# A change to a kernel

A Trainium2 kernel in Tile. Each change is traced through the code before it is run; then its result is given, and at the end why.

## The inputs

From the reference program:

~~~python
D_MODEL = 1024
BATCH = 1
SEQ = 2048
DEPTH = 1
N_META = 16
D_MIX = D_MODEL
GLA_HEADS = 4
GLA_DK = D_MIX // 4 // GLA_HEADS
GLA_DV = D_MIX // 2 // GLA_HEADS
GLA_RANK = 16
GLA_TAU = 16.0
GLA_CHUNK = 64
GLA_PAD = GLA_CHUNK - N_META
SWA_HEADS = 8
SWA_KV_HEADS = 2
SWA_GROUP = SWA_HEADS // SWA_KV_HEADS
SWA_HD = D_MIX // 2 // SWA_HEADS
SWA_WINDOW = 128
SWA_BLOCK = 128
ROPE_DIM = SWA_HD // 4
ROPE_THETA = 500000.0
D_FF = 4 * D_MODEL
EPS = 1e-5
IN_SIZES = (GLA_HEADS * GLA_DK,
            GLA_HEADS * GLA_DK,
            GLA_HEADS * GLA_DV,
            GLA_HEADS * GLA_DV,
            GLA_RANK,
            SWA_HEADS * SWA_HD,
            SWA_KV_HEADS * SWA_HD,
            SWA_KV_HEADS * SWA_HD)
D_IN = sum(IN_SIZES)
kernel_name = "hybrid_gla_swa_sink_meta_layer"
_drawn_inputs = setup_inputs
def setup_inputs(seed: int = 0) -> dict:
    key = jax.random.key(seed)
    ks = jax.random.split(key, 14)
    f32 = jnp.float32
    nrm = lambda k, shape, s: jax.random.normal(k, shape, f32) * s
    return {
        "x": nrm(ks[0], (BATCH, SEQ, D_MODEL), 1.0),
        "meta_tokens": nrm(ks[1], (N_META, D_MODEL), 1.0),
        "norm_mix_w": 1.0 + nrm(ks[2], (DEPTH, D_MODEL), 0.02),
        "w_in": nrm(ks[3], (DEPTH, D_MODEL, D_IN), D_MODEL ** -0.5),
        "w_gate_up": nrm(ks[4], (DEPTH, GLA_RANK, GLA_HEADS * GLA_DK), GLA_RANK ** -0.5),
        "b_gate": nrm(ks[5], (DEPTH, GLA_HEADS * GLA_DK), 0.1),
        "gla_norm_w": 1.0 + nrm(ks[6], (DEPTH, GLA_DV), 0.02),
        "sinks": nrm(ks[7], (DEPTH, SWA_HEADS), 1.0),
        "w_out": nrm(ks[8], (DEPTH, D_MIX, D_MODEL), D_MIX ** -0.5),
        "norm_ff_w": 1.0 + nrm(ks[9], (DEPTH, D_MODEL), 0.02),
        "w_ff1": nrm(ks[10], (DEPTH, D_MODEL, D_FF), D_MODEL ** -0.5),
        "w_ff2": nrm(ks[11], (DEPTH, D_FF, D_MODEL), D_FF ** -0.5),
        "final_norm_w": 1.0 + nrm(ks[12], (D_MODEL,), 0.02),
    }
def setup_inputs(seed=0):
    import zlib
    import numpy as np
    out = dict(_drawn_inputs(seed))
    spreads = {}
    factors = {'norm_mix_w': 3.112,
     'b_gate': 2.82,
     'gla_norm_w': 6.356,
     'sinks': 64.0,
     'norm_ff_w': 10.108,
     'final_norm_w': 8.265}
    for name, (base, spread) in spreads.items():
        noise = np.random.default_rng([zlib.crc32(name.encode()), seed]).standard_normal(out[name].shape)
        drawn = base * np.exp(spread * noise) if base else spread * noise
        out[name] = __import__('jax').numpy.asarray(drawn.astype(out[name].dtype))
    for name, factor in factors.items():
        out[name] = (out[name] * factor).astype(out[name].dtype)
    return out
~~~

## The kernel

This version passes the check below. Parts that the changes do not touch are left out, as marked.

~~~python
# ... lines 1 to 4 stand in the diff
from concourse import mybir
F32 = mybir.dt.float32
F32R = mybir.dt.float32r
U8 = mybir.dt.uint8
U32 = mybir.dt.uint32
AF = mybir.ActivationFunctionType
ALU = mybir.AluOpType
PSUM = bass.MemoryType.PSUM
DRAM = bass.MemoryType.DRAM
P = 128
D = 1024
L = 2048
KT = 8
NM = 16
NB = 512
TB = L // NB
# ... lines 21 to 24 left out
VH = 328
LEVELS = (64, 32, 16, 8, 4, 2, 1)
JOINT = 24
PLAIN = 32 - JOINT
GROUPS = [list(range(0, 8))] + ([list(range(8, PLAIN))] if PLAIN > 8 else [])
HALF_WAY = 3
# ... lines 31 to 36 stand in the diff
    def __init__(self, tc, a, out):
        self.tc, self.nc, self.a, self.out = tc, tc.nc, a, out
    def consts(self, cp):
# ... lines 40 to 42 left out
        self.nmix, self.nff, self.nfin = t[:, 0:8], t[:, 8:16], t[:, 16:24]
        self.sinks, self.hsel, self.gn, self.hmask = t[:, 24:32], t[:, 32:34], t[:, 34:35], t[:, 35:39]
        self.ones = cp.tile([P, P], F32, name="ones", tag="ones")
        nc.vector.memset(self.ones, 1.0)
# ... lines 47 to 50 left out
        ps = self.px.tile([P, NB], F32, name="warm", tag="sx")
        for _ in range(n):
# ... lines 53 to 74 left out
    def sumsq_add(self, src, acc, kt, n=NB, parts=P, fast=False):
        nc = self.nc
        if kt == 0:
            nc.scalar.activation(acc, src, AF.Square)
            return
        s = self.np_.tile([P, NB], F32, name="sq", tag="sq", bufs=3)[:parts, :n]
        nc.scalar.activation(s, src, AF.Square)
        (nc.vector if fast else nc.gpsimd).tensor_tensor(acc, acc, s, ALU.add)
    def rstd_bc(self, acc, n=NB, last=None):
        nc = self.nc
        ps = self.px.tile([P, NB], F32, name="psn", tag="sx")[:, :n]
        nc.tensor.matmul(ps, lhsT=self.ones, rhs=acc, start=True, stop=last is None)
        if last is not None:
            nc.tensor.matmul(ps, lhsT=self.ones, rhs=last, start=False, stop=True)
        return self.rsqrt_of(ps, n)
    def rsqrt_of(self, ps, n=NB):
        rb = self.np_.tile([P, NB], F32, name="rb", tag="rb", bufs=3)[:, :n]
        self.normed = self.rsqrt(self.np_, ps, n, 1.0 / D, rb), self.exped
        return rb
# ... lines 94 to 96 left out
        ps = self.px.tile([P, NB], F32, name="psn", tag="sx")[:n, :m]
        for j, acc in enumerate(accs):
            nc.tensor.matmul(ps[:, j : j + 1], lhsT=acc, rhs=self.ones[:, :1], start=True, stop=True)
        self.rsqrt(self.np_, ps, m, 1.0 / D, out, parts=n)
    def split_w(self, src, n=1024, key=None):
        nc, wp = self.nc, self.wp
        raw = wp.tile([P, 1024], F32, name="raw", tag="raw")[:, :n]
# ... lines 104 to 107 left out
        wh = wp.tile([P, 1024], F32R, name="wh", tag="wh")[:, :n]
        wl = wp.tile([P, 1024], F32R, name="wl", tag="wl")[:, :n]
# ... lines 110 to 112 left out
        if key not in self.low_at:
            nc.vector.tensor_tensor(wl, raw, wh.bitcast(F32), ALU.subtract)
            if key:
                at = self.low_at[key] = len(self.low_at)
                nc.sync.dma_start(out=self.lows[at, :, :n], in_=wl.bitcast(F32))
        return wh, wl
    def unit(self, name, dt=F32R, pool=None):
        pool = pool or self.ap_
        return pool.tile([P, 1024], dt, name=name, tag=pool.name)
# ... lines 122 to 124 left out
    def halves(self, name, dt, keep=None):
        rest = []
        def half():
            if not rest:
                t = self.unit(name, dt)
                if keep is not None:
                    keep.append(t)
                rest.extend((t[:, :NB], t[:, NB:]))
            return rest.pop(0)
        return half
# ... lines 135 to 139 left out
    def mm3(self, ps, wh, wl, ah, al, first, last, skip=False):
        nc = self.nc
        nc.tensor.matmul(ps, lhsT=wh, rhs=ah, start=first, stop=False, skip_group_check=skip)
        nc.tensor.matmul(ps, lhsT=wl, rhs=ah, start=False, stop=False, skip_group_check=skip)
        nc.tensor.matmul(ps, lhsT=wh, rhs=al, start=False, stop=last, skip_group_check=skip)
    def product(self, w, act, nk=KT, k0=0, n=NB, pool=None):
        wh, wl = w
        pool, tag = pool or (self.pd, "d")
        ps = pool.tile([P, NB], F32, name="psd", tag=tag)[:, :n]
# ... lines 149 to 193 left out
    def in_prep(self, blk, between=()):
        nc, a = self.nc, self.a
        acc = self.np_.tile([P, NB], F32, name="acc", tag="acc", bufs=2)
# ... lines 197 to 211 left out
        ps = self.pd.tile([P, NB], F32, name="psd", tag="d")[:, :48]
# ... lines 213 to 224 left out
        st = sp.tile([P, NB], F32, name="st", tag="st", bufs=3)
# ... lines 226 to 246 left out
            pt = self.px.tile([P, NB], F32, name="psn", tag="sx")
# ... lines 248 to 254 left out
        u, accs, rb, ws, xs = [[], []], [], [], [], {}
# ... lines 256 to 264 left out
            t = wp.tile([P, 768], F32, name="raw", tag="w0", bufs=4)
# ... lines 266 to 269 left out
            h = wp.tile([P, 768], F32R, name="wh", tag="h0", bufs=5)[:, :n]
            l = wp.tile([P, 768], F32R, name="wl", tag="l0", bufs=5)[:, :n]
# ... lines 272 to 283 left out
                accs.append(self.np_.tile([P, NB], F32, name="acc", tag="acc", bufs=2))
# ... lines 285 to 289 left out
        raw = {}
# ... lines 291 to 297 left out
        raw[1, 1] = load_w(2, 4)
# ... lines 299 to 303 left out
        raw[1] = raw[1, 1]
# ... lines 305 to 342 left out
    def in_proj(self, hf, sp, pools=None):
        nc, a = self.nc, self.a
        u, rb, accs, cs = [], [], [], []
# ... lines 346 to 390 left out
                    st = sp.tile([P, NB], F32, name="st", tag="st", bufs=3)[:, :VH]
# ... lines 392 to 396 left out
        first, last = range(F_Q, F_Q + 3), range(NFEAT - 3, NFEAT)
# ... lines 398 to 495 left out
        for _ in cover:
            pass
        later = [lambda f=f, v=v: f(v) for f in (rest(7, "12"), fourth, rest(5, "11")) for v in range(2)]
# ... lines 499 to 516 left out
        wh, wl = (self.wp.tile([P, 1024], F32R, name=n, tag=n)[:, : 2 * VH] for n in ("wh", "wl"))
# ... lines 518 to 586 left out
        def store(tok, ch, ps, other=None):
            st = sp.tile([P, NB], F32, name="st", tag="st", bufs=3)[:, :VH]
            if other is None:
                nc.scalar.activation(st, ps, AF.Copy, scale=rt[:, tok : tok + 1])
            else:
                STT(st, ps, rt[:, tok : tok + 1], other, ALU.mult, ALU.add)
            nc.sync.dma_start(out=self.vals[tok, :, ch * VH : (ch + 1) * VH], in_=st)
        order = [(p, i) for p in (1, 2, 6, 7, 4, 5, 3) for i in range(2)]
        at = 2
        def ahead(n):
            nonlocal at
            while at < min(n, len(order)):
                prepare(*order[at])
                at += 1
# ... lines 601 to 604 left out
        one, two, three = {}, {}, {}
# ... lines 606 to 663 left out
        wh = self.wp.tile([P, 1024], F32R, name="wh", tag="wh")
        wl = self.wp.tile([P, 1024], F32R, name="wl", tag="wl")
# ... lines 666 to 680 left out
        lo, up = slice(0, NB), slice(NB, 1024)
# ... lines 682 to 773 left out
        lo, up = slice(0, 64), slice(64, P)
# ... lines 775 to 780 left out
        h1 = kr[up, 2, cols].bitcast(F32)
# ... lines 782 to 792 left out
        blk, j = b // 4, b % 4
# ... lines 794 to 804 left out
        lo, up = slice(0, 64), slice(64, P)
# ... lines 806 to 828 left out
        for _ in range(START):
# ... lines 830 to 885 left out
        st = sp.tile([P, 8, 4], F32, name="sst", tag="sst", bufs=2)
# ... lines 887 to 895 left out
        hs = slice(4 * kv, 4 * kv + 4)
# ... lines 897 to 954 left out
        lo, up = slice(0, 64), slice(64, P)
# ... lines 956 to 986 left out
        ps = self.pd.tile([P, NB], F32, name="lr", tag="d")
# ... lines 988 to 995 left out
        ps = self.gpsum("z")
# ... lines 997 to 1004 left out
        at, n = 0, 512
# ... lines 1006 to 1025 left out
        ps = self.gpsum("kT")
# ... lines 1027 to 1033 left out
        ps = self.gpsum("kv")
# ... lines 1035 to 1049 left out
        wh = gp.tile([P, 256], F32R, name="wgh", tag="kT", bufs=1)
# ... lines 1051 to 1054 left out
        front, last = self.gla_front(gp, self.gla_gates(0, gp)), L // 256 - 1
# ... lines 1056 to 1071 left out
        for _ in gates:
# ... lines 1073 to 1099 left out
        for _ in outs:
# ... lines 1101 to 1115 left out
        for _ in gates:
# ... lines 1117 to 1125 left out
        ps = self.gpsum("lv")
# ... lines 1127 to 1172 left out
        ps = self.pd.tile([P, NB], F32, name="dg", tag="d")
# ... lines 1174 to 1223 left out
    def gla_out(self, b, gp, AT, qB, kT, v, eB):
# ... lines 1225 to 1232 left out
        st = gp.tile([P, 2, 4], F32, name="gst", tag="gst")
# ... lines 1234 to 1247 left out
        ps = self.outer(kT, v, P)
# ... lines 1249 to 1259 left out
        rf = r.rearrange("p a b -> p (a b)")
# ... lines 1261 to 1272 left out
    def load_mix(self, blks, mx, pool=None):
        nc = self.nc
        for i, blk in enumerate(blks):
# ... lines 1276 to 1278 left out
                t = self.wp.tile([P, 1024], F32, name="mx", tag="raw")
# ... lines 1280 to 1288 left out
    def start_mix(self, blks, pool=None):
        mx = []
        return self.load_mix(blks, mx, pool), mx
    def out_proj(self, blk, mx, halloc, acc, after=None, ws=()):
        nc, a = self.nc, self.a
        hs = []
        for m in range(KT):
            w = ws[m] if m < len(ws) else self.split_w(a["wo"][m].rearrange("p k c -> p (k c)"), key=("wo", m))
            h = halloc()
            nc.sync.dma_start(out=h, in_=a["x"][blk, :, m, :])
            ps = yield from self.product(w, lambda k: mx[k])
            nc.vector.tensor_tensor(h, h, ps, ALU.add)
            self.sumsq_add(h, acc, m, fast=True)
            hs.append(h)
            if after:
                after(m, h)
            yield
        return hs
    def acc_tile(self):
        return self.np_.tile([P, NB], F32, name="acc", tag="acc", bufs=2)
    def trunk(self, blk, ahead_of, hid_unit, last):
        nc, a = self.nc, self.a
        ahead, mx = self.ahead or self.start_mix([blk])
        for _ in ahead:
            pass
        self.ahead = None
        acc = self.acc_tile()
        units = []
        def keep(m, h):
            nc.sync.dma_start(out=self.hmid[blk, :, m, :], in_=h)
        hs = yield from self.out_proj(blk, mx[0], self.halves("h", F32, units), acc, keep)
        f = []
        for m in range(KT):
            f.append(self.pair("f"))
# ... lines 1323 to 1336 stand in the diff
                self.rms.append(rb[0])
            r = self.np_.tile([P, NB], F32, name="fr", tag="sq", bufs=3)
            nc.vector.scalar_tensor_tensor(r, ps, 0.0, rb[0], ALU.max, ALU.mult)
            nc.scalar.activation(r, r, AF.Square)
            t = hid_unit(ff)
            h, l = t[:, :NB], t[:, NB:]
            nc.scalar.activation(h, r, AF.Copy)
            nc.vector.tensor_tensor(l, r, h.bitcast(F32), ALU.subtract)
            if last and ff in groups[0]:
                nc.sync.dma_start(out=self.held[ff], in_=t.bitcast(F32))
# ... lines 1347 to 1359 stand in the diff
            for m in range(KT):
                w = self.split_w(lambda t: self.w2_load(t, group, m), len(group) * P, ("w2", g, m))
                ps = yield from self.product(w, lambda k: hid[group[k]], len(group))
                nc.vector.tensor_tensor(hs[m], hs[m], ps, ALU.add)
                if g == len(groups) - 1:
                    if m % 2:
                        nc.sync.dma_start(out=self.hpart[blk, :, m - 1 : m + 1, :], in_=two(units[m // 2]))
                    if not last and m >= 2:
# ... lines 1368 to 1375 stand in the diff
        for g, group in enumerate(groups):
            until = group[-1] + 2 if g < len(groups) - 1 else group[-1] + 1
            while done < until:
                yield from up(done)
# ... lines 1380 to 1402 stand in the diff
        wl = self.wp.tile([P, 1024], F32R, name="wl", tag="wl")
        nc.scalar.activation(wh, src, AF.Copy)
        return (wh, wl), lambda: nc.vector.tensor_tensor(wl, src, wh.bitcast(F32), ALU.subtract)
    def w2_load(self, t, group, m):
        at = 0
        while at < len(group):
            k = group[at] % 8
            n = min(8 - k, len(group) - at)
            src = self.a["w2"][group[at] // 8, m, :, k : k + n, :].rearrange("p k c -> p (k c)")
# ... lines 1412 to 1429 stand in the diff
            self.nc.sync.dma_start(out=u.bitcast(F32), in_=self.held[len(hid)])
            hid.append((u[:, :NB], u[:, NB:]))
    def normed_tile(self, t, u, rb):
        for k in range(2):
            h = t[:, k * NB : (k + 1) * NB]
            m = 2 * u + k
            self.nc.vector.scalar_tensor_tensor(h, h, self.nff[:, m : m + 1], rb, ALU.mult, ALU.mult)
    def stage(self, blks, ax, hb, pq, spots):
        nc = self.nc
        ops = {n: [] for n in range(1, 8)}
        hu = [[], []]
        st = dict(blks=blks, ax=ax, hb=hb, pq=pq, ops=ops, hu=hu, rb=[])
        def op_hi(n, src):
            h, l = self.unit("oh", F32R, spots[n].pop(0)), self.unit("ol", F32R, spots[n].pop(0))
            nc.scalar.activation(h, src, AF.Copy)
            for c in (slice(0, NB), slice(NB, 1024)):
                ops[n].append((h[:, c], l[:, c]))
            return lambda: nc.vector.tensor_tensor(l, src, h.bitcast(F32), ALU.subtract)
        def normed(j, u):
            self.normed_tile(hu[j][u], u, st["rb"][j])
# ... lines 1450 to 1509 stand in the diff
            self.w2_load(raw, GROUPS[0], m)
        else:
            self.nc.sync.dma_start(out=raw, in_=self.a["wo"][m].rearrange("p k c -> p (k c)"))
    def cov_low(self, st, m):
        wl = st.setdefault("cov_wl", {})[m] = self.wp.tile([P, 1024], F32R, name="wl", tag="wl")
        if m > 1:
            at = self.low_at[("w2", 0, m) if st["tail"] else ("wo", m)]
            self.nc.sync.dma_start(out=wl.bitcast(F32), in_=self.lows[at])
        return wl
    def cov_split(self, st, m):
        nc = self.nc
        wh = self.wp.tile([P, 1024], F32R, name="wh", tag="wh")
        wl = st.get("cov_wl", {}).pop(m, None) or self.cov_low(st, m)
        st["cov_wl"].pop(m, None)
        raw = st["cov_raw"].pop(m)
        nc.scalar.activation(wh, raw, AF.Copy)
# ... lines 1526 to 1572 stand in the diff
        nc, a = self.nc, self.a
        tail, blks, ax, hb, pq = (st[n] for n in ("tail", "blks", "ax", "hb", "pq"))
        hu, rb, ops, op_hi, normed = (st[n] for n in ("hu", "rb", "ops", "op_hi", "normed"))
# ... lines 1576 to 1581 stand in the diff
        def raw_tile(name):
            return self.wp.tile([P, 1024], F32, name=name, tag="raw")
        def w_load(j, i):
# ... lines 1585 to 1588 left out
        def hi_a(j):
            w, W[j]["lo_a"] = w_hi(W[j]["r0"])
# ... lines 1591 to 1612 left out
        lows = {}
        def hi(n, u, src):
            lows[n, u] = op_hi(n, src)
        b11, b21, b12, b22 = hu[0][:2], hu[0][2:], hu[1][:2], hu[1][2:]
        t1 = [None, None]
# ... lines 1618 to 1620 left out
        def sum_2(u):
            TT(b11[u], b22[u], t1[u], ALU.subtract)
            hi(6, u, b11[u])
        def sum_3(u):
            TT(b12[u], b22[u], b12[u], ALU.subtract)
        def sum_4(u):
            TT(b21[u], b21[u], b11[u], ALU.subtract)
        add_up = lambda: (sums(0), sum_d(0))
        now = 0
        chain = [
            (1.23, 0, lambda: sum_1(0)),
            (1.23, 0, lambda: sum_2(0)),
            (1.23, 0, lambda: sum_1(1)),
            (1.23, 0, lambda: sum_2(1)),
            (1.23, 6, lambda: lows[6, 0]()),
            (1.23, 6, lambda: lows[6, 1]()),
            (0, 0, lambda: hi(5, 0, t1[0])),
            (1.23, 0, lambda: sum_3(0)),
            (1.23, 5, lambda: lows[5, 0]()),
            (0, 0, lambda: hi(5, 1, t1[1])),
            (1.23, 0, lambda: sum_3(1)),
            (1.23, 5, lambda: lows[5, 1]()),
            (1.23, 0, lambda: sum_4(0)),
            (1.23, 0, lambda: sum_4(1)),
            (0, 0, lambda: hi_a(0), 10),
            (1.23, 1, lambda: W[0]["lo_a"]()),
            (2.8, 0, add_up, 12),
            (0, 0, lambda: hi_b(0)),
            (1.23, 6, lambda: W[0]["lo_b"]()),
            (0, 0, lambda: hi(7, 0, b12[0]), 16),
            (0, 0, lambda: hi(7, 1, b12[1])),
            (0, 0, lambda: hi_c(0)),
            (1.23, 7, lambda: lows[7, 0]()),
            (1.23, 5, lambda: W[0]["lo_c"]()),
            (1.23, 7, lambda: lows[7, 1]()),
            (0, 0, lambda: hi_d(0), 17),
            (0, 0, lambda: hi(4, 0, b21[0])),
            (0.69, 8, lambda: W[0]["lo_d"]()),
            (0, 0, lambda: hi(4, 1, b21[1]), 18),
            (1.23, 4, lambda: lows[4, 0]()),
            (1.23, 4, lambda: lows[4, 1]()),
            (0, 0, lambda: hi(3, 0, b22[0]), 19),
            (0, 0, lambda: hi(3, 1, b22[1])),
# ... lines 1664 to 1677 stand in the diff
            budget += us
            while chain and budget >= chain[0][0] and (len(chain[0]) < 4 or now >= chain[0][3]):
                cost, _, fn = chain.pop(0)[:3]
                budget -= cost
                fn()
# ... lines 1683 to 1698 stand in the diff
            if i % 2 == 0:
                if i // 2 + 1 < 8:
                    self.cov_split(st, i // 2 + 1)
                if i // 2 + 2 < 8 and i // 2 + 2 not in st["cov_raw"]:
# ... lines 1703 to 1752 stand in the diff
                c = slice(k * P, (k + 1) * P)
                self.mm3(ps, wh[:, c], wl[:, c], h, l, first and k == 0, k == 3, True)
        def relu2(x):
            nc.scalar.activation(x, x, AF.Relu)
            nc.scalar.activation(x, x, AF.Square)
        def bank(i):
            pool, tag = ((self.pd, "d"), (pq, "q"))[i]
# ... lines 1760 to 1775 left out
        def close_2(o):
            TT(o["u2"], o["c11"], o["t5"], ALU.add)
            o["t4"], _ = self.pair("t4", F32)
            TT(o["t4"], o["s"], o["u2"], ALU.subtract)
        if tail:
            W2 = Second(self, ax, hb, pq, ((0, 1, 2, 3), (4, 5, 6)), 0, 0, hops, (self.hres[0], self.hres[1]))
            W2.add_last()
# ... lines 1783 to 1790 stand in the diff
            mids = old is not None and old["j"] < full
            for slot, (n, b) in enumerate(((1, "b0"), (6, "b1"), (2, "b0"), (5, "b2"), (7, "b1"), (4, "b3"), (3, "b2"))):
                if n in (5, 4):
                    o[b] = bank(n == 4)
                todo = plan[min(j, 1)][slot] if nxt else ""
# ... lines 1796 to 1798 left out
                if mids and slot == 2:
# ... lines 1800 to 1855 left out
                if slot == 5:
# ... lines 1857 to 1859 left out
                if "c" in todo:
                    hi_c(j + 1)
# ... lines 1862 to 1869 stand in the diff
        close_0(old)
        W2.prepare_lo(1)
        while later:
            later.pop(0)()
        if not tail:
            to_ops(old, ((1, "s"), (2, "c11")))
            W2.job(0, lambda: (close_1(old), to_ops(old, ((4, "t5"), (6, "t3")))), front=True)
# ... lines 1877 to 1886 stand in the diff
    def last_down(self, blks, hs, units, hid, ws, rest, pq):
        nc = self.nc
        pools = ((self.pd, "d"), (pq, "q"))
        def final(nb, c, acc, sq=None):
            n = c.stop - c.start
            rf = self.rstd_bc(acc[:, c], n, sq)
            yield
            for m in (0, 1, 4, 5):
                h = units[nb][m % 2][m // 4].rearrange("p (two c) -> p two c", two=2)[:, :, c]
                o = self.unit("o", F32).rearrange("p (k c) -> p k c", k=1024 // n)[:, :2, :]
# ... lines 1897 to 1900 left out
        for nb, c in [(0, slice(0, NB)), (1, slice(0, 256)), (1, slice(256, NB))]:
            n = c.stop - c.start
            tail = nb == 1 and c.stop == NB
# ... lines 1904 to 1939 left out
        for _ in todo:
            pass
    def drive(self, dense, until=lambda: False):
        for _ in dense:
            self.mix_stage()
            if until():
                return
    def mix_stage(self):
        for s in list(self.streams):
            if next(s, self) is self:
                self.streams.remove(s)
    def need_mix(self, n):
        while min(self.done_s, self.done_g) < n:
            self.mix_stage()
    def run(self):
        tc, nc = self.tc, self.nc
        nc.scalar.preload_act_table_set("natural_log_exp_and_others")
# ... lines 1957 to 1963 stand in the diff
        self.half_way = False
        with (
            tc.tile_pool(name="scratch", bufs=1, space=DRAM) as dr,
            tc.tile_pool(name="const", bufs=1) as cp,
            tc.tile_pool(name="norm", bufs=1) as self.np_,
            tc.tile_pool(name="wts", bufs=3) as self.wp,
            tc.tile_pool(name="acts", bufs=16) as self.ap_,
            contextlib.ExitStack() as rest,
            tc.tile_pool(name="pd", bufs=3, space=PSUM) as self.pd,
            tc.tile_pool(name="px", bufs=2, space=PSUM) as self.px,
        ):
            self.feat = dr.tile([TB, P, NFEAT, NB], F32, name="feat", tag="feat")
            self.vals = dr.tile([L // P, P, VC], F32, name="vals", tag="vals")
            self.mix = dr.tile([TB, P, KT, NB], F32, name="mix", tag="mix")
            self.hres = dr.tile([2, P, KT, NB], F32, name="hres", tag="hres")
            self.hops = dr.tile([7, 7, P, 2, NB], F32, name="hops", tag="hops")
            self.hops_j = dr.tile([JOINT // 4, 7, P, 2, NB], F32, name="hops_j", tag="hops_j")
            self.hmid = dr.tile([2, P, KT, NB], F32, name="hmid", tag="hmid")
            self.hpart = dr.tile([2, P, KT, NB], F32, name="hpart", tag="hpart")
# ... lines 1983 to 1989 stand in the diff
            sa = left.enter_context(tc.tile_pool(name="sa", bufs=1, side="right"))
            metas = contextlib.ExitStack()
            self.mp = metas.enter_context(tc.tile_pool(name="mp", bufs=1, side="right"))
            with (
                tc.tile_pool(name="w0", bufs=1) as w0,
                tc.tile_pool(name="pe", bufs=3, space=PSUM) as pe,
# ... lines 1996 to 1998 left out
            with (
                tc.tile_pool(name="tw", bufs=16) as self.tw,
                tc.tile_pool(name="vw", bufs=1) as self.vw,
                tc.tile_pool(name="pe", bufs=3, space=PSUM) as self.pe,
# ... lines 2003 to 2006 left out
            with (
                tc.tile_pool(name="pm", bufs=1, space=PSUM) as self.pm,
                tc.tile_pool(name="mixc", bufs=1) as mc,
                tc.tile_pool(name="swa", bufs=1) as sp,
                tc.tile_pool(name="gla", bufs=1) as gp,
            ):
# ... lines 2013 to 2023 left out
                hb = self.hb = rest.enter_context(tc.tile_pool(name="hb", bufs=5, side="right"))
                hid_unit = lambda ff: self.unit("hid", F32R, hb if ff % 9 < 5 else self.ap_)
                self.drive(self.trunk(0, lambda: self.start_mix([1]), hid_unit, False))
                last = self.trunk(1, None, lambda ff: self.unit("hid", F32R), True)
                self.drive(last, lambda: self.half_way)
                self.need_mix(16)
            with (
                tc.tile_pool(name="ax", bufs=16) as ax,
                tc.tile_pool(name="pq", bufs=3, space=PSUM) as pq,
            ):
# ... lines 2034 to 2040 stand in the diff
        (0, 0, False, "c21", ALU.add),
        (3, 3, False, "c21", ALU.add),
# ... lines 2043 to 2048 left out
    def __init__(self, lay, ax, hb, pq, groups, flip, k0, hops, srcs):
        self.lay, self.nc, self.a, self.ax, self.hb, self.pq = lay, lay.nc, lay.a, ax, hb, pq
        self.w_hi, self.k0, self.hops, self.srcs = lay.w_hi, k0 // 2, hops, srcs
# ... lines 2052 to 2054 left out
        for pairs in groups:
# ... lines 2056 to 2067 left out
        self.R, self.B, self.w, self.b, self.acc, self.low = {}, {}, {}, {}, {}, {}
# ... lines 2069 to 2083 left out
        for s in range(2, len(self.steps)):
            self.job(s - self.AHEAD, self.prepare, s)
        for u in range(2):
            self.job(3 * n, self.sum_acc, "f", "e", "f", u)
            self.job(3 * n + 1, self.sum_acc, "e", "e", "x", u)
        self.hid, self.ws, self.raw = [None] * 4, [None] * 8, {}
    def add_last(self):
        for k, at in enumerate((34, 36, 39, 40)):
            self.job(at - 4, self.load_hid, k)
            self.job(at, self.split_hid, k)
# ... lines 2094 to 2117 stand in the diff
    def load_r(self, kp, quad):
        t = self.R[kp, quad] = self.lay.unit("rw", F32, self.ax)
        k = 2 * (self.k0 + kp)
        src = self.a["w2q"][k : k + 2, :, quad * NB : (quad + 1) * NB]
        self.nc.sync.dma_start(out=two(t), in_=src.rearrange("k p c -> p k c"))
    def load_b(self, s):
        st = self.steps[s]
        t = self.B[s] = self.lay.unit("b", F32)
        self.nc.sync.dma_start(out=two(t), in_=self.hops[st["kp"], st["op"]])
    def load_acc(self, name, j, odd, pool=None):
        self.acc[name] = []
# ... lines 2129 to 2146 left out
        self.hid[k] = self.split(self.raw["h", k])
# ... lines 2148 to 2158 left out
    def sum_4(self, kp):
        self.combine(kp, 1, 1, 0, ALU.subtract)
# ... lines 2161 to 2163 left out
        st = self.steps[s]
# ... lines 2165 to 2176 left out
    def before(self, slot):
        if slot % 2 == 0:
            self.do(slot // 2)
        if slot == -4:
            self.prepare_hi(0)
        elif slot == -2:
            self.prepare_lo(0)
            self.prepare_hi(1)
    def do(self, at):
        for fn in self.jobs.pop(at, ()):
            fn()
    def run(self):
        lay, nc = self.lay, self.nc
        pools = ((lay.pd, "d"), (self.pq, "q"))
# ... lines 2191 to 2196 left out
        for s, st in enumerate(self.steps):
# ... lines 2198 to 2212 left out
        acc = self.acc
        tiles = {n: [acc[n][m // 2][:, (m % 2) * NB : (m % 2 + 1) * NB] for m in range(4)] for n in ("c11", "c21", "e", "f")}
        hs = [[None] * KT for _ in range(2)]
# ... lines 2216 to 2218 left out
        rest = [lambda: evict(*read)]
# ... lines 2220 to 2274 left out
    hs = np.zeros((P, 2), np.float32)
# ... lines 2276 to 2293 left out
~~~

## The check

Each version is built for the chip and then run in the instruction-level simulator with its race detector on. The run must end, and the outputs must be finite and agree with the reference within bounds. A version can fail by a data race, a semaphore race, a deadlock, NaN or inf, wrong values, a read of memory that it has not written, or a refusal by the build. The simulator fills memory that was never written with NaN and refuses most reads of bytes that still belong to an earlier tile. Tile gives a tile its slot at its first write; tiles of one tag take their slots in the order in which the code first writes them, while other ready work may be reordered; a deadlock over slots is found when the kernel is built. The race detector takes semaphore waits and drains, with what follows from them, as order. Queue order serves between TensorE's matmuls and transposes, except in the row-tile case below; on another engine it does not order a compute instruction's write after an earlier compute instruction's read, whatever the distance. It also counts as data races, when nothing orders them, two engines on one PSUM bank and 32-partition quadrant, reads included; two matmuls from different row tiles of one tiling mode into one bank and quadrant; and two Pool instructions in which different Q7 cores both read or both write the same 16 partitions, the cores being counted from each operand's start partition. A wait on an engine's compute instruction covers its earlier compute instructions. Most reads of SBUF or PSUM bytes last written under another tensor's name are refused, padding included.

## Change 1, to the kernel above

~~~diff
--- before.py
+++ after.py
@@ -1,4 +1,5 @@
 import contextlib
+import itertools
 import numpy as np
 import concourse.bass as bass
 import concourse.tile as tile
@@ -31,6 +32,8 @@
 F_SK, F_SQ, F_Q, F_K, F_R = 0, 1, 5, 7, 9
 NFEAT = 13
 START, PACE = 9, 9
+HU = ((12, 9), (10, 7), (7, 4), (5, 2))
+HELD = ((3, (1, 1, 0)), (2, (1, 1, 0)), (1, (1, 0)))[:]
 def two(t):
     return t.rearrange("p (k c) -> p k c", k=2)
 class Layer:
@@ -1323,14 +1326,14 @@
             self.split_scaled(hs[m], self.nff[:, m : m + 1], f[m])
         rb = []
         hid = {}
-        early = self.early_steps = self.early()
+        early = self.early() if last else None
         ws = []
         def weights(ff):
             return self.split_w(a["w1"][ff].rearrange("p k c -> p (k c)"), key=("w1", ff))
         def up(ff):
             w = ws.pop() if ws else weights(ff)
             ps = yield from self.product(w, lambda k: f[k])
-            if last and HALF_WAY - 2 < ff < PLAIN - 1:
+            if last and 0 < ff < PLAIN - 1:
                 ws.append(weights(ff + 1))
             if not rb:
                 rb.append(self.rstd_bc(acc))
@@ -1347,13 +1350,8 @@
             else:
                 hid[ff] = h, l
             if last:
-                self.half_way = ff >= HALF_WAY
-                if ff <= HALF_WAY:
+                for _ in range(8 // PLAIN):
                     next(early, None)
-                    next(early, None)
-                else:
-                    for _ in range(3):
-                        next(self.prefetch, None)
             yield
         def down(g):
             group = groups[g]
@@ -1368,8 +1366,6 @@
                         self.ahead = self.ahead or ahead_of()
                         for _ in range(2 if len(group) < 8 else 3):
                             next(self.ahead[0], None)
-                if last:
-                    next(self.prefetch, None)
                 yield
         groups = GROUPS
         done = 0
@@ -1380,23 +1376,10 @@
                 done += 1
             if g or not last:
                 yield from down(g)
-    def outputs(self, blk, tiles):
-        nc = self.nc
-        acc = self.acc_tile()
-        for m in range(KT):
-            self.sumsq_add(tiles[m], acc, m, fast=True)
-            if m % 2:
-                yield
-        rf = self.rstd_bc(acc)
-        yield
-        for m in range(KT + 1):
-            if m < KT:
-                h = tiles[m]
-                nc.vector.scalar_tensor_tensor(h, h, self.nfin[:, m : m + 1], rf, ALU.mult, ALU.mult)
-            if m:
-                nc.sync.dma_start(out=self.out[blk, :, m - 1, :], in_=tiles[m - 1])
-            if m % 2 == 0:
-                yield
+        if last:
+            for _ in early:
+                pass
+            yield from self.third()
     def w_hi(self, src):
         nc = self.nc
         wh = self.wp.tile([P, 1024], F32R, name="wh", tag="wh")
@@ -1412,18 +1395,33 @@
             self.nc.sync.dma_start(out=t[:, at * P : (at + n) * P], in_=src)
             at += n
     def early(self):
-        nc = self.nc
-        self.hu0, (self.mix2, self.mx2) = [], self.start_mix([2], lambda k: self.hb if k < 5 else self.ap_)
-        for u in range(4):
-            t = self.unit("hu", F32)
-            nc.sync.dma_start(out=two(t), in_=self.hmid[0, :, 2 * u : 2 * u + 2, :])
-            self.hu0.append(t)
-        yield
-        for u in range(6):
-            next(self.mix2)
-            if u < 4:
-                self.normed_tile(self.hu0[u], u, self.rms[0])
-            yield
+        mix, self.mx2 = self.start_mix([2], lambda k: self.hb if k < 5 else self.ap_)
+        yield from mix
+    def third(self):
+        nc = self.nc
+        self.hu = [[], []]
+        def before():
+            for blk in range(2):
+                for u in range(4):
+                    t = self.unit("hu", F32)
+                    nc.sync.dma_start(out=two(t), in_=self.hmid[blk, :, 2 * u : 2 * u + 2, :])
+                    self.hu[blk].append(t)
+                yield
+            for blk in range(2):
+                for u in range(4):
+                    self.normed_tile(self.hu[blk][u], u, self.rms[blk])
+                    if u % 2:
+                        yield
+        self.prefetch = before()
+        units = []
+        def after(m, h):
+            if m % 2:
+                nc.sync.dma_start(out=self.hres[0, :, m - 1 : m + 1, :], in_=two(units[m // 2]))
+            self.half_way = m >= HALF_WAY
+            for _ in range(2):
+                next(self.prefetch, None)
+        self.acc2 = self.acc_tile()
+        yield from self.out_proj(2, self.mx2[0], self.halves("h", F32, units), self.acc2, after)
     def held_units(self, hid, pools):
         for pool in pools:
             u = self.unit("hid", F32R, pool)
@@ -1450,60 +1448,34 @@
         st.update(op_hi=op_hi, normed=normed)
         return st
     def joint_pair(self, blks, ax, hb, pq):
-        nc, a = self.nc, self.a
-        spots = {1: [ax] * 4, 2: [ax] * 4, 6: [ax] * 4, 5: [None] * 4, 7: [hb] * 4, 4: [hb, ax, None, None], 3: [ax] + [None] * 3}
+        spots = {
+            1: [hb] * 4, 2: [ax] * 4, 6: [ax] * 4, 5: [None] * 4, 7: [ax] * 4,
+            4: [hb, ax, None, None], 3: [ax] + [None] * 3,
+        }
         st = self.stage(blks, ax, hb, pq, spots)
         st.update(tail=False, rb=self.rms, t1=[None, None])
-        for _ in self.early_steps:
-            pass
-        st["mx"], mix = self.mx2, self.mix2
-        hu = st["hu"]
-        hu[0] += self.hu0
-        self.hu0 = None
-        def load():
-            for u in range(4):
-                t = self.unit("hu", F32, ax)
-                nc.gpsimd.dma_start(out=two(t), in_=self.hmid[blks[1], :, 2 * u : 2 * u + 2, :])
-                hu[1].append(t)
-        def norm(u):
-            st["normed"](1, u)
-            st["normed"](1, u + 1)
-        def op(n, u):
-            st["op_hi"](n, hu[0][u])()
-            st["op_hi"](n, hu[0][u + 1])()
-        def prefetch():
-            load()
-            for _ in range(3):
-                next(mix, None)
-                yield
-            op(1, 0)
-            next(mix, None)
-            yield
-            norm(0)
-            yield
-            norm(2)
-            yield
-            op(2, 2)
-            yield
-            for _ in mix:
-                yield
-        self.prefetch = prefetch()
+        for j in range(2):
+            st["hu"][j] += self.hu[j]
+        self.hu = None
+        mix, st["mx"] = self.start_mix([3], ax)
+        self.prefetch = itertools.chain(self.prefetch, mix)
         return st
     def joint_run(self, st):
-        nc = self.nc
+        for _ in self.prefetch:
+            pass
         for m in range(3):
             self.cov_load(st, m)
         self.cov_split(st, 0)
-        for _ in self.prefetch:
-            pass
-        st["hid"], st["units"], st["acc"] = st["mx"][0], [], self.acc_tile()
-        for u in range(4):
-            t = self.unit("h", F32)
-            nc.sync.dma_start(out=two(t), in_=self.a["x"][2, :, 2 * u : 2 * u + 2, :])
-            st["units"].append(t)
-        st["hs"] = [st["units"][m // 2][:, (m % 2) * NB : (m % 2 + 1) * NB] for m in range(KT)]
+        st["hid"], st["units"], st["acc"], st["hs"] = st["mx"][0], [], self.acc_tile(), []
+        for u in range(2):
+            self.cov_unit(st, u)
         with self.tc.manual_schedule():
             self.ordered(st)
+    def cov_unit(self, st, u):
+        t = self.unit("h", F32)
+        self.nc.sync.dma_start(out=two(t), in_=self.a["x"][3, :, 2 * u : 2 * u + 2, :])
+        st["units"].append(t)
+        st["hs"] += [t[:, :NB], t[:, NB:]]
     def cov_load(self, st, m):
         raw = st.setdefault("cov_raw", {})[m] = self.wp.tile([P, 1024], F32, name="raw", tag="raw")
         if st["tail"]:
@@ -1526,47 +1498,16 @@
         if m < 2:
             nc.vector.tensor_tensor(wl, raw, wh.bitcast(F32), ALU.subtract)
         st.setdefault("cov_w", {})[m] = wh, wl
-    def tail_pair(self, blks, ax, hb, pq):
-        nc, a = self.nc, self.a
-        spots = {1: [ax] * 4, 2: [ax] * 4, 6: [ax] * 4, 5: [ax] * 3 + [None], 7: [hb] * 4, 4: [hb] + [None] * 3, 3: [None] * 4}
+    def tail_stage(self, blks, ax, hb, pq):
+        spots = {
+            1: [hb] * 4, 2: [ax] * 3 + [None], 6: [None] * 4, 5: [ax, ax, None, None], 7: [ax] * 4,
+            4: [ax] * 4, 3: [hb, ax, ax, None],
+        }
         st = self.stage(blks, ax, hb, pq, spots)
-        st.update(tail=True, t1=[ax, ax], hs=self.left[0], rb=[self.rb2], hid=[])
-        ahead, mx = self.ahead
-        self.ahead = None
-        acc = st["acc"] = self.acc_tile()
-        hu, normed, op_hi = st["hu"], st["normed"], st["op_hi"]
-        for u in range(4):
-            t = self.unit("hu", F32)
-            nc.sync.dma_start(out=two(t), in_=self.hres[0, :, 2 * u : 2 * u + 2, :])
-            hu[0].append(t)
-        done = []
-        def store(m, h):
-            nc.sync.dma_start(out=self.hres[1, :, m, :], in_=h)
-        def after(m, h):
-            done.append((m, h))
-            if m:
-                store(*done[m - 1])
-            for _ in range((2, 2, 0, 2, 1, 1, 1, 1)[m]):
-                next(self.finish, None)
-            if m in (4, 5):
-                normed(0, 2 * m - 8)
-                normed(0, 2 * m - 7)
-            if m in (6, 7):
-                op_hi(m - 5, hu[0][2 * m - 12])()
-                op_hi(m - 5, hu[0][2 * m - 11])()
-            if m == 3:
-                self.held_units(st["hid"], [hb] * 5)
-            if m == 7:
-                self.cov_load(st, 0)
-                self.cov_load(st, 1)
-                self.held_units(st["hid"], [None] * 3)
-                store(m, h)
-        for _ in ahead:
-            pass
-        yield from self.out_proj(blks[1], mx[0], self.halves("h", F32, hu[1]), acc, after, self.left[1])
-        for _ in self.finish:
-            pass
-        self.cov_split(st, 0)
+        st.update(tail=True, t1=[None, None], hid=[])
+        return st
+    def tail_pair(self, st):
+        st["hs"] = self.left[0]
         with self.tc.manual_schedule():
             self.ordered(st)
     def ordered(self, st):
@@ -1576,6 +1517,8 @@
         hs1, hid3, w_hi = st["hs"], st["hid"], self.w_hi
         nj, j0, full = (16, 0, 14) if tail else (JOINT // 2, PLAIN // 2, JOINT // 2)
         hops = self.hops if tail else self.hops_j
+        nk = len(GROUPS[0]) if tail else KT
+        rest = self.rest if tail else []
         lo_half, up_half = slice(0, NB), slice(NB, 1024)
         TT = nc.vector.tensor_tensor
         W = {}
@@ -1664,14 +1607,16 @@
             (1.23, 3, lambda: lows[3, 0]()),
             (1.23, 3, lambda: lows[3, 1]()),
         ]
-        if tail:
-            chain[:0] = [
-                (3.0, 0, lambda: rb.append(self.rsqrt_of(psn))),
-                (1.38, 0, lambda: normed(1, 0)),
-                (1.38, 0, lambda: normed(1, 1)),
-                (1.38, 0, lambda: normed(1, 2)),
-                (1.38, 0, lambda: normed(1, 3)),
-            ]
+        chain[:0] = [
+            (0, 0, lambda: hi(1, 0, b11[0])),
+            (0, 0, lambda: hi(1, 1, b11[1])),
+            (1.23, 1, lambda: lows[1, 0]()),
+            (0, 0, lambda: hi(2, 0, b21[0])),
+            (1.23, 1, lambda: lows[1, 1]()),
+            (0, 0, lambda: hi(2, 1, b21[1])),
+            (1.23, 2, lambda: lows[2, 0]()),
+            (1.23, 2, lambda: lows[2, 1]()),
+        ]
         budget = 0.0
         def work(us):
             nonlocal budget
@@ -1683,16 +1628,16 @@
         def need(n):
             while any(c[1] == n for c in chain):
                 work(max(chain[0][0] - budget, 0))
-        psn, adds = None, None
+        adds = None
         def cov_add(m, ps):
             TT(hs1[m], hs1[m], ps, ALU.add)
             if tail:
-                nc.sync.dma_start(out=self.hone[m // 2, :, m % 2, :], in_=hs1[m])
+                nc.sync.dma_start(out=self.hone[1, m // 2, :, m % 2, :], in_=hs1[m])
                 return
             if 0 < m < KT - 1:
                 self.sumsq_add(hs1[m - 1], st["acc"], m - 1, fast=True)
             if m % 2:
-                nc.sync.dma_start(out=self.hres[0, :, m - 1 : m + 1, :], in_=two(st["units"][m // 2]))
+                nc.sync.dma_start(out=self.hres[1, :, m - 1 : m + 1, :], in_=two(st["units"][m // 2]))
         for i in range(16):
             m, half = i // 2, i % 2
             now = i
@@ -1703,50 +1648,54 @@
                     self.cov_load(st, i // 2 + 2)
             if i in (6, 11):
                 w_load(0, int(i == 11))
+            if not tail and i in (3, 7):
+                self.cov_unit(st, (i + 1) // 4 + 1)
             if half == 0:
                 ps = self.pd.tile([P, NB], F32, name="psd", tag="d")
             wh, wl = st["cov_w"][m]
-            for k in range(4 * half, 4 * half + 4):
+            for k in range(nk // 2 * half, nk // 2 * (half + 1)):
                 c = slice(k * P, (k + 1) * P)
-                self.mm3(ps, wh[:, c], wl[:, c], *hid3[k], k == 0, k == 7)
-            if i == 1 and tail:
-                psn = self.px.tile([P, NB], F32, name="psn", tag="sx")
-                nc.tensor.matmul(psn, lhsT=self.ones, rhs=st["acc"], start=True, stop=True)
+                self.mm3(ps, wh[:, c], wl[:, c], *hid3[k], k == 0, k == nk - 1)
             if adds:
                 cov_add(*adds)
             adds = (m, ps) if half else None
             if i >= (2 if tail else 0):
                 work(2.72 - ((0.69 if tail else 1.38) if half == 0 else 0))
+            while tail and rest and i < 2:
+                rest.pop(0)()
+                if i == 0 and len(rest) < 3:
+                    break
         cov_add(*adds)
         now = 16
         if not tail:
             budget = 0.0
-        f_acc, f_state = None, {}
-        def f_load(u):
-            t = f_state[u] = self.unit("h1", F32)
-            nc.sync.dma_start(out=two(t), in_=self.hone[u])
-        def f_square(u, i):
-            nonlocal f_acc
-            if f_acc is None:
-                f_acc = self.acc_tile()
-            self.sumsq_add(f_state[u][:, i * NB : (i + 1) * NB], f_acc, 2 * u + i, fast=True)
-        def f_norm():
-            f_state["rf"] = self.rstd_bc(f_acc)
-        def f_scale(u, i):
-            h = f_state[u][:, i * NB : (i + 1) * NB]
+        f_acc, f_state = [None, None], {}
+        def f_load(b, u):
+            t = f_state[b, u] = self.unit("h1", F32)
+            nc.sync.dma_start(out=two(t), in_=self.hone[b, u])
+        def f_square(b, u, i):
+            if f_acc[b] is None:
+                f_acc[b] = self.acc_tile()
+            self.sumsq_add(f_state[b, u][:, i * NB : (i + 1) * NB], f_acc[b], 2 * u + i, fast=True)
+        def f_norm(b):
+            f_state["rf", b] = self.rstd_bc(f_acc[b])
+        def f_scale(b, u, i):
+            h = f_state[b, u][:, i * NB : (i + 1) * NB]
             m = 2 * u + i
-            nc.vector.scalar_tensor_tensor(h, h, self.nfin[:, m : m + 1], f_state["rf"], ALU.mult, ALU.mult)
+            nc.vector.scalar_tensor_tensor(h, h, self.nfin[:, m : m + 1], f_state["rf", b], ALU.mult, ALU.mult)
             if i:
-                nc.sync.dma_start(out=self.out[1, :, m - 1 : m + 1, :], in_=two(f_state[u]))
+                nc.sync.dma_start(out=self.out[b, :, m - 1 : m + 1, :], in_=two(f_state[b, u]))
         later = []
         if not tail:
-            later.append(lambda: setattr(self, "rb2", self.rstd_bc(st["acc"])))
-        for of in (f_square, f_scale) if tail else ():
-            for u in range(4):
-                later += [lambda u=u: f_load(u), lambda: None, lambda: None]
-                later += [lambda u=u, i=i, of=of: of(u, i) for i in range(2)]
-            if of is f_square:
-                later += [lambda: None, f_norm]
+            later.append(lambda: st2["rb"].append(self.rstd_bc(self.acc2)))
+            later.append(lambda: st2["rb"].append(self.rstd_bc(st["acc"])))
+        for b in range(2) if tail else ():
+            for of in (f_square, f_scale):
+                for u in range(4):
+                    later += [lambda b=b, u=u: f_load(b, u), lambda: None, lambda: None]
+                    later += [lambda b=b, u=u, i=i, of=of: of(b, u, i) for i in range(2)]
+                if of is f_square:
+                    later += [lambda: None, lambda b=b: f_norm(b)]
         def pair_product(ps, w, n, first):
             wh, wl = w
             for k, (h, l) in enumerate(ops[n]):
@@ -1783,8 +1732,10 @@
         else:
             pairs = tuple(range(nj // 2))
             part = self.hpart[0], self.hmid[1]
-            W2 = Second(self, ax, hb, pq, (pairs[:3], pairs[3:]), 1, PLAIN // 2, hops, (part[0], part[1]))
-            W2.add_mix(st)
+            n = 3 + len(pairs) % 2
+            W2 = Second(self, ax, hb, pq, (pairs[:n], pairs[n:]), 1, PLAIN // 2, hops, (part[0], part[1]))
+            st2 = self.tail_st = self.tail_stage([2, 3], ax, hb, pq)
+            W2.add_tail(st2)
         for j in range(nj):
             o = {"j": j, "b0": bank(0), "b1": bank(1)}
             nxt = j < nj - 1
@@ -1862,8 +1813,10 @@
                     sum_d(j + 1)
                 if slot == 6:
                     relu2(o["s"])
-                if j >= 2 and slot in (3, 6, 0) and later:
-                    later.pop(0)()
+                if j >= 2 and slot in (3, 6, 0):
+                    for _ in range(2):
+                        if later:
+                            later.pop(0)()
                 if j >= nj - 2:
                     W2.before(7 * (j - nj) + slot)
             old = o
@@ -1877,10 +1830,10 @@
             W2.job(1, lambda: (close_2(old), to_ops(old, ((5, "u2"), (3, "t4")))), front=True)
         hs, units, hid, ws, rest = W2.run()
         if not tail:
-            for fn in rest:
-                fn()
-            self.finish = self.outputs(blks[0], hs[0])
-            self.left = hs[1], W2.wo
+            self.rest = rest
+            for m in range(KT):
+                rest.append(lambda m=m: nc.sync.dma_start(out=self.hone[0, m // 2, :, m % 2, :], in_=hs[0][m]))
+            self.left = (hs[1],)
             return
         for _ in self.last_down(blks, hs, units, hid, ws, rest, pq):
             pass
@@ -1957,7 +1910,6 @@
         self.have_v = self.have_s = self.have_r = 0
         self.done_s = self.done_g = 0
         self.ahead = None
-        self.finish = None
         self.left = None
         self.rms = []
         self.low_at = {}
@@ -1983,7 +1935,7 @@
             self.lows = dr.tile([4 + KT + PLAIN + KT * len(GROUPS), P, 1024], F32, name="lows", tag="lows")
             self.held = dr.tile([8, P, 1024], F32, name="held", tag="held")
             self.hlast = dr.tile([4, P, 2, NB], F32, name="hlast", tag="hlast")
-            self.hone = dr.tile([4, P, 2, NB], F32, name="hone", tag="hone")
+            self.hone = dr.tile([2, 4, P, 2, NB], F32, name="hone", tag="hone")
             self.consts(cp)
             self.warm_up()
             left = contextlib.ExitStack()
@@ -2034,7 +1986,7 @@
                 st = self.joint_pair([0, 1], ax, hb, pq)
                 self.drive(last)
                 self.joint_run(st)
-                self.drive(self.tail_pair([2, 3], ax, hb, pq))
+                self.tail_pair(self.tail_st)
 class Second:
     AHEAD = 2
     ORDER = (
@@ -2094,24 +2046,23 @@
         for mp, at in enumerate((42, 44, 45, 47)):
             self.job(at - 5, self.load_w, mp)
             self.job(at, self.split_ws, mp)
-    def add_mix(self, st):
+    def add_tail(self, st):
         lay, end = self.lay, len(self.steps)
-        lay.ahead = lay.start_mix([3], self.ax)
-        self.wo = []
-        def ahead():
-            next(lay.ahead[0], None)
-        for i in range(4):
-            self.job(end - 10 + 2 * i, ahead)
-            self.job(end - 8 + 2 * i, ahead)
-        def wo_load():
-            self.raw["wo"] = lay.wp.tile([P, 1024], F32, name="raw", tag="raw")
-            self.nc.sync.dma_start(out=self.raw["wo"], in_=self.a["wo"][0].rearrange("p k c -> p (k c)"))
-        def wo_split():
-            w, lo = lay.w_hi(self.raw["wo"])
-            lo()
-            self.wo.append(w)
-        self.job(end - 6, wo_load)
-        self.job(end - 1, wo_split)
+        def load(j, u):
+            t = lay.unit("hu", F32, self.ax)
+            self.nc.sync.dma_start(out=two(t), in_=lay.hres[j, :, 2 * u : 2 * u + 2, :])
+            st["hu"][j].append(t)
+        def norm(j, u):
+            st["normed"](j, u)
+        for i, (at, then) in enumerate(HU):
+            for u in range(2):
+                self.job(end - at, load, i // 2, 2 * (i % 2) + u)
+                self.job(end - then + u, norm, i // 2, 2 * (i % 2) + u)
+        for at, pools in HELD:
+            self.job(end - at, lay.held_units, st["hid"], [self.ax if p else None for p in pools])
+        self.job(end - 3, lay.cov_load, st, 0)
+        self.job(end - 2, lay.cov_load, st, 1)
+        self.job(end - 1, lay.cov_split, st, 0)
     def job(self, at, fn, *args, front=False):
         jobs = self.jobs.setdefault(at, [])
         jobs.insert(0 if front else len(jobs), lambda: fn(*args))
~~~

### Trace

1. The hunks, in order.
- `itertools` is imported. New tables `HU` and `HELD` give job times and pools.
- Trunk: `early` exists only for `last`, runs once per `ff`, and is drained before the new `self.third()`.
- `outputs` is removed.
- `early` now loads mix block 2 (5 units in `hb`, 3 in `ap_`). `third` projects block 2 and prefetches 8 `hu` units from `hmid`.
- `joint_pair`: new `spots`; mix block 3 goes into `ax`. `joint_run` and `cov_unit` load `x[3]`.
- `tail_stage` and `tail_pair`: new spots; no covered projection before `ordered`.
- `ordered`: ops 1 and 2 join the chain, `rest` is drained at i<2, and `hone` gains a block index.
- `later` doubles. `Second.add_tail` replaces `add_mix`. `finish` is dropped.

2. Trunk and `third`. PLAIN = 8, so `GROUPS` has one group and `8 // PLAIN` = 1. `down(0)` is skipped for `last`.
- `third` loads `hmid[0]` and `hmid[1]`. Both are written by `keep` as `out=self.hmid[blk, :, m, :]` in each trunk.
- Each `after` calls `next` twice. At m=0 both blocks are loaded. At m=1 and m=2 they are normalised with `rms[0]` and `rms[1]`, both appended at the first `ff` of each trunk. At m=3 `before` is exhausted and `half_way` becomes True.
- From m=4 the attribute is the chain with mix 3, since `after` reads `self.prefetch` at call time.
- `hres[0]` is stored at odd m from a full unit. This closes.

3. Are the statistics tiles enough? `acc` has bufs=2, and `acc2` and `st["acc"]` are live together. Trunk 1's `acc` died at its `rstd_bc`. `rb` has bufs=3. The two `rms` tiles are last used by `normed_tile` in `third`, before `later` appends two entries to `st2["rb"]`, `acc2` first. The index j matches `hres[j]`. This closes.

4. Does the joint pair fit its pools? In the cover, `ax` holds mix 3 (8), op 2 (4) and op 6 (4), which is 16. Op 7 is gated at `now >= 16`, after the covered matmuls that read the mix, and then needs 4 plus 2 for ops 4 and 3. `hb` holds op 1 (4) and one of op 4, which is 5.
- `ap_` holds `hu` 8 and h units 0 and 1, giving 10. At i=3 unit 2 and t1[0] make 12, and at i=4 t1[1] makes 13.
- At i=6 `cov_add(2)` squares hs1[1] and frees unit 0, leaving 12. hi(5,0) writes its high tile, 13. At i=7 unit 3 makes 14 and low(5,0) makes 15.
- t1[0] is then free (14), and the second pair of op 5 makes 16. The limit is 16, so it fits exactly.
- `sum_1` is left out. It is taken to create t1 from the pool in `st["t1"]`.

5. `cov_unit`: i=3 gives u=2 and i=7 gives u=3. `st["hs"] +=` extends the same list that `hs1` names. hs1[4] is first used by `cov_add(4)` at i=10. This closes.

6. What enters `ax` before the tail's `ordered`?
- `for i, (at, then) in enumerate(HU): for u in range(2)` makes 8 loads, each `lay.unit("hu", F32, self.ax)`. That is 8 slots.
- `HELD` has (1,1,0), (1,1,0), (1,0), mapped by `self.ax if p else None`. That is 5 in `ax` and 3 in `ap_`.
- Together, 13 of the 16 slots in `tile_pool(name="ax", bufs=16)` are held. Every unit carries `tag=pool.name`, so all share these 16.

7. The tail chain is run by hand. `work` starts at i=2, with 2.03 for even i and 2.72 for odd.
- i=2: budget 2.03; both hi(1) go to `hb`, low(1,0) follows, and then hi(2,0) takes `ax` slot 14.
- i=3: low(1,1), then hi(2,1) from the third entry of `[ax] * 3 + [None]`, then low(2,0). `ax` now holds 16.
- i=4: low(2,1), which lands in `ap_`; sum_1(0).
- i=5: sum_2(0), sum_1(1).
- i=6: sum_2(1) and low(6,0). Op 6 is all None.
- i=7: low(6,1), then hi(5,0). Spots are `5: [ax, ax, None, None]`, so its high tile, and later its low tile, need `ax` slots 17 and 18.

8. Has anything in `ax` been released by then?
- b11: `TT(b21[u], b21[u], b11[u], ...)` in sum_4 reads it, and sum_4 stands after low(5,0) in the chain.
- b21: sum_4 and hi(4) still read it.
- b12: sum_3 and hi(7) are both behind hi(5,0).
- b22: sum_3 and hi(3) are behind it too. All 8 `hu` units are live.
- Op 2's three tiles wait for the pair products, which come after the i loop.
- Held units: `for k in range(nk // 2 * half, nk // 2 * (half + 1))` with nk=8 reads all eight for every m. The last use is at m=7, i=14 and 15.
No slot is free at hi(5,0).

9. Can a holder finish without hi(5,0)? The block runs in `manual_schedule`, so the order is the code's.
- Releasing b11 needs sum_4 on VectorE. That is queued behind low(5,0), which reads hi(5,0)'s output.
- Releasing a held unit needs the m=7 matmuls. Those need `cov_split(st, 7)`, whose `nc.scalar.activation(wh, raw, AF.Copy)` is issued at i=12, behind hi(5,0) on ScalarE. `manual_schedule` keeps ScalarE's instructions in code order, so it cannot overtake.
Both ways of freeing a slot pass through hi(5,0) itself.

10. Could the pool sum hide a spare slot elsewhere? `ap_` at i=7, taking the hs1 units to sit there (the pool in `load_acc` is left out): 3 hs1 units after unit 0 went, 3 held, one low of op 2, t1 2 and op 6 4, which is 13 of 16. Room exists there, but op 5's first pair is bound to `ax`. The two pools do not lend to each other. The old tail had op 1, 2 and 6 (12), t1 (2) and two of op 5 in `ax`, exactly 16, with the third after t1[0] went. The new tail exceeds 16 by one at the high tile and by two at the low.

11. Remaining places.
- `hone[0]` is written from `rest` at i<2 and `hone[1]` by `cov_add`. Both precede the `f_load` calls, which run from j>=2, under the same DRAM tile name.
- `f_acc` is a list mutated inside closures, so it needs no nonlocal.
- GPSIMD gets no new PSUM operand. Pool accounting within Second is partly left out.

12. Forecast. The joint phase fits. In the tail, `ax` holds 8 `hu`, 5 held and 3 op 2 tiles when hi(5,0) asks for another, and every release lies behind that instruction in queue order. The cycle does not depend on timing and is found when the kernel is built, before any value or race could be seen. The residual doubt lies in the left-out lines for sum_1 and pool handling.

Verdict before the run: it deadlocks (chance of passing: 14 in 100).

### Result

The version deadlocked.

~~~text
DeadlockException: Deadlock detected!
Tile oh_13450 (needed by I-13452, InstActivation from kernel.py::1442) is waiting for a slot of tag 'ax' of pool 'ax' (bufs=16); all of that tag's slots are held by hid_13193, hid_13195, hid_13227, hid_13229, hid_13261, hu_12838, hu_12840, hu_12912, hu_12914, hu_13035, hu_13037, hu_13117, hu_13119, oh_13347, oh_13363, ol_13348.
Tile raw_13498 (needed by I-13499, InstDMACopy from kernel.py::1395) is waiting for a slot of tag 'raw' (without tag= or offset=, a tile's tag is its name) of pool 'wts' (bufs=3); all of that tag's slots are held by r_13415, raw_13413, raw_13458.
If the tiles on a line above must be live at the same time, raise bufs= for their tag or give some of them another tag.
  line 2239, in kernel: with tile.TileContext(nc) as tc:
~~~

## Trying a fix

Steps 6 to 9 found it: tag 'ax', bufs=16, is held by eight hu, five hid and three op 2 tiles when hi(5,0) asks through `5: [ax, ax, None, None]`. Op 5 must avoid `ax`; `hb` and `ap_` have room, while op 3 moves there to keep `ap_` unchanged.

~~~diff
--- before.py
+++ after.py
@@ -1501,6 +1501,6 @@
     def tail_stage(self, blks, ax, hb, pq):
         spots = {
-            1: [hb] * 4, 2: [ax] * 3 + [None], 6: [None] * 4, 5: [ax, ax, None, None], 7: [ax] * 4,
-            4: [ax] * 4, 3: [hb, ax, ax, None],
+            1: [hb] * 4, 2: [ax] * 3 + [None], 6: [None] * 4, 5: [hb, None, None, None], 7: [ax] * 4,
+            4: [ax] * 4, 3: [ax] * 4,
         }
         st = self.stage(blks, ax, hb, pq, spots)
~~~

Op 5 takes the fifth `hb` slot and three of `ap_`, which peaks near 15. After the cover, `ax` holds 13 before op 3, reaches 16 at each low tile and settles at 15; the old spots would have needed 17 there. The `ap_` share stays 8. The risks are left-out users of `hb`, and the `load_r` units of `Second`, which now find fewer early releases in `ax`. Chance of passing: 64 in 100.

The patched version passed the check.

The run confirms that the new spots let the build finish and that the outputs pass; the patched version was not run on a chip. It cures the fault and adds no order. It gives up the room of op 5's first pair in `ax` and of op 3 in `hb` and `ap_`. The count of 17 for the old op 3 spots and the room in `hb` and `ap_`, which rests on left-out lines, were not tested alone.

## Why change 1 failed

The deciding rule comes from the message and the code: all slots of the tag are held, and each release is ordered behind the tile that asks, because under `manual_schedule` nothing moves ahead of an earlier instruction on its own engine. Before the change `ax` held no `hid` unit: the old tail put five in `hb` and three in `ap_`. The wait for a `raw` slot is likely a consequence, since that load needs splits and sums behind the stuck activation.

On a chip. The build stops while the instructions are being ordered, so no program exists and nothing reaches a chip.

The trace in hindsight. Steps 6 to 9 decided it. Re-adding the chain budget (2.03 and 2.72) puts `hi(5, 0, t1[0])` at i=7, as step 7 states. The result removes the doubt about `sum_1` as far as `ax` goes: no t1 tile is among its holders. Steps 4 and 10 rested on left-out lines, for `sum_1` and `load_acc`; the pass of the patched version agrees with step 10 that `ap_` had room, without proving its count. The second wait, on tag `raw`, was not forecast.

To carry over. When a change moves tiles between pools under a manual schedule, add up the tag's live tiles at each new request, and check that the instruction freeing the next slot stands before the request in code order.
